# A change to a kernel

A Trainium2 kernel in Tile. Each change is traced through the code before it is run; then its result is given, and at the end why.

## The inputs

From the reference program:

~~~python
D_MODEL = 2048
BATCH = 1
SEQ = 256
DEPTH = 2
N_EVEN = (DEPTH + 1) // 2
N_ODD = DEPTH // 2
A_HEAD_DIM = 64
A_HEADS = D_MODEL // 128
A_KV_HEADS = A_HEADS // 8
A_WIDTH = A_HEADS * A_HEAD_DIM
A_KV_WIDTH = A_KV_HEADS * A_HEAD_DIM
WINDOW = 128
A_BLOCK = 128
ROPE_THETA = 10000.0
B_HEAD_DIM = 128
B_HEADS = (D_MODEL // 2) // B_HEAD_DIM
B_WIDTH = B_HEADS * B_HEAD_DIM
B_CHUNK = 16
LB_FLOOR = 1e-30
C_HEAD_DIM = 128
C_HEADS = D_MODEL // C_HEAD_DIM
C_WIDTH = C_HEADS * C_HEAD_DIM
C_BLOCK = 128
EVEN_SPLITS = [A_WIDTH, A_KV_WIDTH, A_KV_WIDTH, A_WIDTH, B_WIDTH, B_WIDTH, B_WIDTH, B_WIDTH]
EVEN_IN = sum(EVEN_SPLITS)
EVEN_MIX = A_WIDTH + B_WIDTH
ODD_IN = 4 * C_WIDTH
EPS = 1e-6
HEAD_DIM = 128
N_HEADS = D_MODEL // HEAD_DIM
BRANCH_WIDTH = N_HEADS * HEAD_DIM
DSWA_PATTERNS = ((128, 1), (512, 4), (2048, 16))
N_GROUPS = 3
DSWA_QBLOCK = 128
MOBA_BLOCK = 256
MOBA_TOPK = 3
MOBA_QCHUNK = 16
N_MIXERS = 2
N_A = (DEPTH + 1) // 2
N_B = DEPTH // 2
NEG = -1e30
def setup_inputs(seed=0):
    out = dict(first_inputs(seed))
    for name, value in second_inputs(seed + 1).items():
        if name != "x":
            out[name + "_2"] = value
    return out
def setup_inputs(seed=0):
    import zlib
    import numpy as np
    out = dict(_drawn_inputs(seed))
    spreads = {}
    factors = {'ln_even': 4.323,
     'q_norm_a': 8.0,
     'k_norm_a': 8.0,
     'sinks_a': 8.0,
     'g_norm_b': 6.285,
     'ln_odd': 5.235,
     'norm_w_2': 8.0,
     'mod_b_2': 5.685,
     'final_norm_w_2': 2.843}
    for name, (base, spread) in spreads.items():
        noise = np.random.default_rng([zlib.crc32(name.encode()), seed]).standard_normal(out[name].shape)
        drawn = base * np.exp(spread * noise) if base else spread * noise
        out[name] = __import__('jax').numpy.asarray(drawn.astype(out[name].dtype))
    for name, factor in factors.items():
        out[name] = (out[name] * factor).astype(out[name].dtype)
    return out
~~~

## The kernel

This version passes the check below. Parts that the changes do not touch are left out, as marked.

~~~python
from collections import deque
from contextlib import ExitStack
import numpy as np
import concourse.bass as bass
import concourse.tile as tile
from concourse import mybir
from concourse._compat import with_exitstack
F32 = mybir.dt.float32
F32R = mybir.dt.float32r
I32 = mybir.dt.int32
AF = mybir.ActivationFunctionType
ALU = mybir.AluOpType
AX = mybir.AxisListType
D = 2048
NT = 256
NKC = 16
EPS = 1e-6
NEG = -1e30
RAW_B, HI_B, LO_B = 4, 5, 4
PAGE_B, T2_B = 9, 10
C_ID, C_ONE, C_NONE, C_NU, C_LT, C_LE, C_LET, C_GTT, C_COS, C_SIN = (
    0, 128, 256, 384, 512, 640, 768, 896, 1024, 1088)
C_W = 1152
L_W = 1536
def _consts():
    i = np.arange(128)
    cp = np.zeros((128, C_W), np.float32)
# ... lines 28 to 45 left out
        same = (i[:, None] // (2 * m)) == (i[None, :] // (2 * m))
# ... lines 47 to 58 left out
    def __init__(self):
        self.hi = [None] * 4
        self.lo = [None] * 4
class Chunk:
    def __init__(self, w, c0, n, mode="x", bm=False, done=None, done_b=None, kind="in"):
        self.w, self.c0, self.n, self.mode, self.bm = w, c0, n, mode, bm
        self.done, self.done_b, self.kind = done, done_b, kind
        self.ps = None
        self.pieces = []
        self.started = set()
class Raw:
    def __init__(self, kind, src, k, n):
        self.kind, self.src, self.k, self.n = kind, src, k, n
        self.t = None
        self.left = 0
class Piece:
    def __init__(self, raw, k0, nk, n, kc0):
        self.raw, self.k0, self.nk, self.n, self.kc0 = raw, k0, nk, n, kc0
        self.hi = self.lo = None
class ModUnit:
    def __init__(self, raw, part, col, kg, j):
        self.raw, self.part, self.col, self.kg, self.j = raw, part, col, kg, j
@with_exitstack
def two_stacks_kernel(ctx: ExitStack, tc: tile.TileContext, A, out, layers="EODM"):
    nc = tc.nc
    V, S, G, PE = nc.vector, nc.scalar, nc.gpsimd, nc.tensor
    P = lambda **k: ctx.enter_context(tc.tile_pool(**k))
    p_c = P(name="c", bufs=1)
# ... lines 87 to 96 left out
    def page(n="pg"):
        return p_pg.tile([128, 1024], F32, tag="pg", name=n)
    def t2(n="t2"):
        return p_t2.tile([128, 512], F32, tag="t2", name=n)
    def sm(n="sm"):
        return p_sm.tile([128, 16], F32, tag="sm", name=n)
    def bank(n="bk"):
        return p_pb.tile([128, 512], F32, tag="b", name=n)
    def act32r(n):
        return p_act.tile([128, 4, 256], F32R, tag="a", name=n)
    def mm(o, l, r, start=True, stop=True, **k):
        PE.matmul(o, l, r, start=start, stop=stop, skip_group_check=True, **k)
    def tr(o, i):
        PE.transpose(o, i, ident)
    def act(o, i, f, **k):
        S.activation(o, i, f, **k)
    def tt(o, a, b, op):
        V.tensor_tensor(o, a, b, op=op)
    def ts(o, a, s1, s2, op0, op1=None):
        if op1 is None:
            V.tensor_scalar(o, a, s1, None, op0=op0)
        else:
            V.tensor_scalar(o, a, s1, s2, op0=op0, op1=op1)
    def stt(o, a, s, b, op0, op1):
        V.scalar_tensor_tensor(o, a, s, b, op0=op0, op1=op1)
    MUL, ADD, SUB, MAX, MIN = ALU.mult, ALU.add, ALU.subtract, ALU.max, ALU.min
    x = p_c.tile([128, 2, D], F32, name="x")
    cp = p_c.tile([128, C_W], F32, name="cp")
    mh = p_c.tile([128, 16], F32, name="mh")
    cs = p_c.tile([128, 16], F32, name="cs")
    ident = cp[:, C_ID:C_ID + 128]
    ones = cp[:, C_ONE:C_ONE + 128]
    pri, bg = deque(), deque()
    width = [2]
    def adv(g):
        try:
            next(g)
            return True
        except StopIteration:
            return False
    def pump(npri=1):
        for _ in range(npri):
            if pri and not adv(pri[0]):
                pri.popleft()
        for g in list(bg)[:width[0]]:
            if not adv(g):
                bg.remove(g)
    def flush_pri():
        while pri:
            if not adv(pri[0]):
                pri.popleft()
    def flush_until(cond, what):
        n = 0
        while not cond():
            pump()
            n += 1
            assert n < 4000, what
    units = deque()
    raws = deque()
    live_raw = [0]
    n_hi, n_lo = [0], [0]
    hi_ptr = deque()
    def dma_ahead():
        while raws and live_raw[0] < RAW_B:
            r = raws.popleft()
            r.t = p_raw.tile([128, 2048], F32, tag="r", name="raw")
            nc.sync.dma_start(r.t.rearrange("p (k n) -> p k n", n=r.n), r.src)
            live_raw[0] += 1
    def raw_done(r):
        r.left -= 1
        if r.left == 0:
            live_raw[0] -= 1
    def split_hi():
        while hi_ptr and n_hi[0] < HI_B and hi_ptr[0].raw.t is not None:
            p = hi_ptr.popleft()
            p.hi = p_hi.tile([128, 1024], F32R, tag="h", name="whi")
            act(p.hi, p.raw.t[:, p.k0 * p.n:(p.k0 + p.nk) * p.n], AF.Copy)
            n_hi[0] += 1
    def split_lo(maxmod=2):
        nm = 0
        while units:
            u = units[0]
            if u.raw.t is None:
                return
            if isinstance(u, ModUnit):
                if nm >= maxmod:
                    return
                nm += 1
                mod_unit(u)
            else:
                if n_lo[0] >= LO_B or u.hi is None:
                    return
                u.lo = p_lo.tile([128, 1024], F32R, tag="l", name="wlo")
                V.tensor_sub(u.lo, u.raw.t[:, u.k0 * u.n:(u.k0 + u.nk) * u.n], u.hi.bitcast(F32))
                n_lo[0] += 1
            units.popleft()
            raw_done(u.raw)
            dma_ahead()
    def ahead():
        split_hi()
        split_lo()
        dma_ahead()
        split_hi()
    def release(p):
        p.hi = p.lo = None
        n_hi[0] -= 1
        n_lo[0] -= 1
# ... lines 204 to 209 left out
        kc = u.kg * 4 + u.j
# ... lines 211 to 217 left out
    def mod_fin(key):
# ... lines 219 to 225 left out
        bk = bank("mb")
# ... lines 227 to 230 left out
        if col == 3:
# ... lines 232 to 242 left out
            dr = p_dr.tile([D], F32, name=f"mod{i}{p}")
            G.dma_start(dr.rearrange("(a b) -> a b", b=128), r[0:16, 0:128])
            mod_row[part] = dr
    def mod_units(parts):
# ... lines 247 to 257 left out
        return us
    def silu_gen(ps, dst, after=None):
        a = dst
        act(a, ps, AF.Abs)
        yield
        act(a, a, AF.Exp, scale=-1.0)
        yield
        act(a, a, AF.Ln, bias=1.0)
        yield
        stt(a, ps, 0.0, a, MIN, SUB)
        yield
        act(a, a, AF.Exp)
        yield
        tt(a, a, ps, MUL)
        if after is not None:
            after()
    def silu2_gen(ps, dst):
        act(dst, ps, AF.Tanh, scale=0.5)
        yield
        stt(dst, dst, 1.0, ps, ADD, MUL)
    class Norm:
        def __init__(self, s_src, sh_src=None):
            self.s_src, self.sh_src = s_src, sh_src
            self.ss = None
# ... lines 282 to 287 left out
            self.ht = Act()
        def prefetch(self, c0, n):
            t = t2("sb")
            G.dma_start(t[:, 0:n], self.s_src()[c0:c0 + n].partition_broadcast(128))
            self.sb[c0] = t
        def load_shift(self):
            if self.sh_src is not None:
                self.sh = [page("sh"), page("sh")]
                for k in range(2):
                    G.dma_start(self.sh[k], self.sh_src()[k * 1024:(k + 1) * 1024].partition_broadcast(128))
        def chunk(self, c0, n, bs, last=True):
            if self.ss is None:
                self.ss = sm("ss")
                V.memset(self.ss, 0.0)
            q = c0 // 512
            if self.xs[q] is None:
                self.xs[q] = p_act.tile([128, 2, 512], F32, tag="a", name="xs")
            o = c0 - q * 512
            for b in bs:
                j = t2("junk")
                act(j[:, 0:n], x[:, b, c0:c0 + n], AF.Square,
                    accum_out=self.ss[:, b * 8 + self.idx[b]:b * 8 + self.idx[b] + 1])
                self.idx[b] += 1
            sb = self.sb[c0]
            if len(bs) == 2:
                tt(self.xs[q][:, :, o:o + n], x[:, :, c0:c0 + n],
                   sb[:, None, 0:n].to_broadcast([128, 2, n]), MUL)
            else:
                b = bs[0]
                tt(self.xs[q][:, b, o:o + n], x[:, b, c0:c0 + n], sb[:, 0:n], MUL)
        def rstd(self, b):
            r = sm("rstd")
            V.tensor_reduce(r[:, 0:1], self.ss[:, b * 8:b * 8 + 8], axis=AX.X, op=ADD)
            ts(r[:, 0:1], r[:, 0:1], 1.0 / D, EPS, MUL, ADD)
            G.tensor_tensor(r[:, 1:2], r[:, 0:1], mh[:, 0:1], op=ALU.pow)
            self.r[b] = r[:, 1:2]
        def hq(self, b):
            self.h[b] = [page("h"), page("h")]
            for q in range(4):
                o = self.h[b][q // 2][:, (q % 2) * 512:(q % 2) * 512 + 512]
                if self.sh is not None:
                    stt(o, self.xs[q][:, b, :], self.r[b],
                        self.sh[q // 2][:, (q % 2) * 512:(q % 2) * 512 + 512], MUL, ADD)
                else:
                    ts(o, self.xs[q][:, b, :], self.r[b], None, MUL)
        def T(self, b, q, ht):
            if ht.hi[q] is None:
                ht.hi[q] = act32r("hhi")
                ht.lo[q] = act32r("hlo")
            src = self.h[b][q // 2]
            bk = bank("hT")
            for j in range(4):
                c = (q % 2) * 512 + j * 128
                tr(bk[:, j * 128:(j + 1) * 128], src[:, c:c + 128])
            bv = bk.rearrange("p (k t) -> p k t", k=4)
            hi = ht.hi[q][:, :, b * 128:(b + 1) * 128]
            act(hi, bv, AF.Copy)
            V.tensor_sub(ht.lo[q][:, :, b * 128:(b + 1) * 128], bv, hi.bitcast(F32))
    yt = [Act()]
    def yT_gen(pg, q, gate=None):
        Y = yt[0]
        yield
        while gate is not None and not gate():
            yield
        yield
        yv = pg.rearrange("p (b f) -> p b f", b=2)
        Y.hi[q] = hi = act32r("yhi")
        lo = act32r("ylo")
        for k2 in range(2):
            bk = bank("yT")
            for k in range(2):
                for b in range(2):
                    kc = k2 * 2 + k
                    tr(bk[:, (k * 2 + b) * 128:(k * 2 + b + 1) * 128], yv[:, b, kc * 128:(kc + 1) * 128])
            bv = bk.rearrange("p (k t) -> p k t", k=2)
            act(hi[:, k2 * 2:k2 * 2 + 2, :], bv, AF.Copy)
            V.tensor_sub(lo[:, k2 * 2:k2 * 2 + 2, :], bv, hi[:, k2 * 2:k2 * 2 + 2, :].bitcast(F32))
            yield
        Y.lo[q] = lo
    def v3(ps):
        return ps.rearrange("p (b f) -> p b f", b=2)
    def ev_T(ps, scale, dst):
        t = page("qk")
        act(t, ps, AF.Copy, scale=scale)
# ... lines 372 to 386 left out
    def ev_copy(ps, dst):
        t = page("v")
        act(t, ps, AF.Copy)
        dst.append(t.rearrange("p (b f) -> p b f", b=2))
        yield
    def ev_silu(ps, dst):
        t = page("sg")
        yield from silu_gen(ps, t)
        dst.append(t.rearrange("p (b f) -> p b f", b=2))
    def ev_silu2(ps, dst):
        t = page("sg")
        yield from silu2_gen(ps, t)
        dst.append(t.rearrange("p (b f) -> p b f", b=2))
    def layer_E():
        cl = p_c.tile([128, L_W], F32, tag="cl", name="cl")
        nc.sync.dma_start(cl, A["const_e"])
        W = A["w_in_even"][0]
        tb = p_pg.tile([128, 1024], F32, tag="pg", name="ropetab")
        ms = p_t2.tile([128, 512], F32, tag="t2", name="emisc")
# ... lines 406 to 417 left out
        G.dma_start(sinkb, A["sinks_a"][0].partition_broadcast(128))
        G.dma_start(gn, A["g_norm_b"][0].partition_broadcast(128))
        G.dma_start(lbt, A["lower_bounds"][0].rearrange("(h p) -> p h", p=128))
        cos = cp[:, C_COS:C_COS + 64].rearrange("p (b f) -> p b f", b=2)
        sin = cp[:, C_SIN:C_SIN + 64].rearrange("p (b f) -> p b f", b=2)
        tabs = []
        def setup():
            for k, (w, sc) in enumerate([(qw, 0.125), (kw, 1.0)]):
                Ct = tb[:, k * 256:k * 256 + 128].rearrange("p (b f) -> p b f", b=2)
                St = tb[:, k * 256 + 128:k * 256 + 256].rearrange("p (b f) -> p b f", b=2)
                w1 = w[:, None, 0:32].to_broadcast([128, 2, 32])
                w2 = w[:, None, 32:64].to_broadcast([128, 2, 32])
                stt(Ct[:, :, 0:32], cos, sc, w1, MUL, MUL)
                stt(Ct[:, :, 32:64], cos, sc, w2, MUL, MUL)
                stt(St[:, :, 0:32], sin, -sc, w2, MUL, MUL)
                stt(St[:, :, 32:64], sin, sc, w1, MUL, MUL)
                tabs.append((Ct, St))
            tt(lb, lbt, lbt, SUB)
            act(lb, lb, AF.Exp)
            V.reciprocal(colA, lb)
            tt(lb, lb, colA, MUL)
            tt(lb, lb, lb, SUB)
            ts(col1, lb, -1.0, 1.0, MUL, ADD)
            ts(colA, lb, 1e-30, None, MAX)
            tt(colk, lb, colA, SUB)
            act(colC, col1, AF.Ln)
            act(colA, colA, AF.Ln, scale=float(2.0 ** 60))
            ts(colA, colA, float(60 * np.log(2.0)), None, SUB)
            tt(colCA, colC, colA, SUB)
        st = {}
        def rope(src, H, tab, outp):
# ... lines 449 to 454 left out
            yield
            r = sm("rq")
            V.tensor_reduce(r[:, 0:2 * H], sq[:, 0:2 * n].rearrange("p (g d) -> p g d", d=64), axis=AX.X, op=ADD)
            ts(r[:, 0:2 * H], r[:, 0:2 * H], 1.0 / 64, EPS, MUL, ADD)
            r2 = sm("rq2")
            G.tensor_tensor(r2[:, 0:2 * H], r[:, 0:2 * H], mh[:, 0:2 * H], op=ALU.pow)
            yield
            q4 = sq[:, 0:2 * n].rearrange("p (b h d) -> p b h d", b=2, d=64)
            rb = r2[:, 0:2 * H].rearrange("p (b h) -> p b h", b=2)
            tt(q4, s4, rb[:, :, :, None].to_broadcast([128, 2, H, 64]), MUL)
            yield
            t = page("rt")
            t4 = t[:, 0:2 * n].rearrange("p (b h d) -> p b h d", b=2, d=64)
            bc = lambda a, w: a[:, :, None, :].to_broadcast([128, 2, H, w])
            tt(t4[:, :, :, 0:32], q4[:, :, :, 32:64], bc(St[:, :, 0:32], 32), MUL)
            tt(t4[:, :, :, 32:64], q4[:, :, :, 0:32], bc(St[:, :, 32:64], 32), MUL)
            yield
            tt(q4, q4, bc(Ct, 64), MUL)
            yield
            tt(outp, q4, t4, ADD)
        def ev_kv(ps):
            pv = v3(ps)
            st["v"] = va = t2("va").rearrange("p (b f) -> p b f", b=2)[:, :, 0:128]
            act(va, pv[:, :, 128:256], AF.Copy)
            kz = page("kz").rearrange("p (v z t) -> p v z t", v=2, z=2)
            G.memset(kz, 0.0)
            akr = t2("akr").rearrange("p (b v z d) -> p b v z d", b=2, v=2, z=2)
            yield from rope(pv[:, :, 0:128], 2, tabs[1], akr[:, :, :, 0, :])
            for b in range(2):
                V.tensor_copy(akr[:, b, :, 1, :], akr[:, b, :, 0, :])
            yield
            bk = bank("kT")
            for v in range(2):
                for b in range(2):
                    tr(bk[:, (v * 2 + b) * 128:(v * 2 + b + 1) * 128],
                       akr[:, b, v, :, :].rearrange("p z d -> p (z d)"))
            bv = bk.rearrange("p (v t) -> p v t", v=2)
            act(kz[0:64, :, 0, :], bv[0:64], AF.Copy)
            V.tensor_copy(kz[64:128, :, 1, :], bv[64:128])
            st["kz"] = kz
            yield
        def ev_q(ps, c):
            aqr = page("aqr")
            yield from rope(v3(ps), 8, tabs[0], aqr.rearrange("p (b h d) -> p b h d", b=2, d=64))
            yield
            yield
            qT = page("aqT").rearrange("p (k t) -> p k t", k=4)
            av = aqr.rearrange("p (b f) -> p b f", b=2)
            for b in range(2):
                bk = bank("aqT")
                for k in range(4):
                    tr(bk[:, k * 128:(k + 1) * 128], av[:, b, k * 128:(k + 1) * 128])
                act(qT[:, :, b * 128:(b + 1) * 128], bk.rearrange("p (k t) -> p k t", k=4), AF.Copy)
                yield
            st["q", c] = qT
        def ev_g(ps, c):
            t = page("ag")
            yield from silu_gen(ps, t)
            st["g", c] = t.rearrange("p (b f) -> p b f", b=2)
            st["y", c] = page("ya").rearrange("p (b f) -> p b f", b=2)
            st["ny", c] = 0
            for p in range(4):
                bg.append(pair(c, p))
        def pair(c, p):
            qT, kz, va, sg, y = st["q", c], st["kz"], st["v"], st["g", c], st["y", c]
            X, Yb = bank("X"), bank("Y")
            for b in range(2):
                mm(X[:, b * 256:(b + 1) * 256], qT[:, p, b * 128:(b + 1) * 128],
                   kz[:, c, :, b * 128:(b + 1) * 128])
            mm(Yb[:, 0:256], qT[:, p, 128:256], kz[:, c, :, 0:128])
            s = t2("s")
            G.memset(s[:, 0:256], NEG)
            act(s[:, 256:512], Yb[:, 0:256], AF.Copy)
            s4 = s.rearrange("p (g j) -> p g j", g=4)
            yield
            V.copy_predicated(s4, cp[:, None, C_LE:C_LE + 128].bitcast(I32).to_broadcast([128, 4, 128]),
                              X.rearrange("p (g j) -> p g j", g=4))
            m = sm("m")
            V.tensor_reduce(m[:, 0:4], s4, axis=AX.X, op=MAX)
            h0 = c * 8 + p * 2
            snk = sinkb[:, None, h0:h0 + 2].to_broadcast([128, 2, 2])
            m22 = m[:, 0:4].rearrange("p (b z) -> p b z", b=2)
            tt(m22, m22, snk, MAX)
            ts(m[:, 4:8], m[:, 0:4], -1.0, None, MUL)
            tt(m[:, 8:12].rearrange("p (b z) -> p b z", b=2), snk, m22, SUB)
            yield
            l = sm("l")
            for k in range(4):
                act(s4[:, k, :], s4[:, k, :], AF.Exp, bias=m[:, 4 + k:5 + k], accum_out=l[:, k:k + 1])
            act(l[:, 8:12], m[:, 8:12], AF.Exp)
            yield
            tt(l[:, 0:4], l[:, 0:4], l[:, 8:12], ADD)
            V.reciprocal(l[:, 4:8], l[:, 0:4])
            yield
            bk = bank("pT")
            for k in range(4):
                tr(bk[:, k * 128:(k + 1) * 128], s4[:, k, :])
            pT = page("pT")
            act(pT[:, 0:256], bk[:, 0:256], AF.Copy)
            b2 = bk[:, 256:512].rearrange("p (z i) -> p z i", z=2)
            for o, cm in ((256, C_LET), (512, C_GTT)):
                tt(pT[:, o:o + 256].rearrange("p (z i) -> p z i", z=2), b2,
                   cp[:, None, cm:cm + 128].to_broadcast([128, 2, 128]), MUL)
            yield
            yield
            ob = bank("oA")
            v0, v1 = va[:, 0, c * 64:c * 64 + 64], va[:, 1, c * 64:c * 64 + 64]
            for z in range(2):
                mm(ob[:, z * 64:z * 64 + 64], pT[:, z * 128:(z + 1) * 128], v0)
                mm(ob[:, 128 + z * 64:192 + z * 64], pT[:, 256 + z * 128:384 + z * 128], v1, stop=False)
                mm(ob[:, 128 + z * 64:192 + z * 64], pT[:, 512 + z * 128:640 + z * 128], v0, start=False)
            yield
            o = s
            tt(o[:, 0:256].rearrange("p (g d) -> p g d", g=4), ob[:, 0:256].rearrange("p (g d) -> p g d", g=4),
               l[:, 4:8, None].to_broadcast([128, 4, 64]), MUL)
            tt(y[:, :, p * 128:(p + 1) * 128], o[:, 0:256].rearrange("p (b f) -> p b f", b=2),
               sg[:, :, p * 128:(p + 1) * 128], MUL)
            st["ny", c] += 1
            if st["ny", c] == 4:
                bg.appendleft(yT_gen(st.pop(("y", c)).rearrange("p b f -> p (b f)"), c))
                st.pop(("q", c)), st.pop(("g", c))
        def ev_f(ps, hf):
            a, b1, n = page("fa"), page("fb"), page("fn")
            act(a, ps, AF.Abs)
            yield
            act(a, a, AF.Exp, scale=-1.0)
            yield
            act(a, a, AF.Ln, bias=1.0)
            yield
            stt(b1, ps, 0.0, a, MIN, SUB)
            stt(n, ps, 0.0, a, MAX, ADD)
            yield
            act(n, n, AF.Exp, scale=-1.0)
            for h in range(4):
                c = hf * 4 + h
                act(a[:, h * 256:(h + 1) * 256], b1[:, h * 256:(h + 1) * 256], AF.Abs, bias=colCA[:, c:c + 1])
            yield
            act(a, a, AF.Exp, scale=-1.0)
            for h in range(4):
                c = hf * 4 + h
                w = slice(h * 256, (h + 1) * 256)
                ts(n[:, w], n[:, w], col1[:, c:c + 1], colk[:, c:c + 1], MUL, ADD)
                ts(b1[:, w], b1[:, w], colC[:, c:c + 1], colA[:, c:c + 1], ADD, MAX)
            yield
            act(a, a, AF.Ln, bias=1.0)
            yield
            tt(b1, b1, a, ADD)
            st["lf", hf], st["k", hf] = b1, n
        def ev_bq(ps, hf):
            t = page("bq")
            yield from silu_gen(ps, t)
            st["bq", hf] = t
            bg.append(levels(hf))
        def ev_bi(ps, hf):
            t = page("bi")
            act(t, ps, AF.Copy)
            st["bi", hf] = t.rearrange("p (b f) -> p b f", b=2)
            yield
        def ev_bg(ps, hf):
            t = page("bg")
            yield from silu_gen(ps, t)
            t4 = t.rearrange("p (g d) -> p g d", d=128)
            tt(t4, t4, gn[:, None, :].to_broadcast([128, 8, 128]), MUL)
            st["bg", hf] = t.rearrange("p (b f) -> p b f", b=2)
        def levels(hf):
# ... lines 620 to 634 left out
            def expo(l):
                m = 1 << l
                E = page("E")
# ... lines 638 to 665 left out
            E = expo(0)
# ... lines 667 to 669 left out
            for l in range(1, 8):
# ... lines 671 to 674 left out
                E = En
# ... lines 676 to 695 left out
            yield
            r = sm("rB")
            for b in range(2):
                sq = t2("sqB")
                act(sq, os_[b], AF.Square)
                V.tensor_reduce(r[:, b * 4:b * 4 + 4], h4(sq), axis=AX.X, op=ADD)
            ts(r[:, 0:8], r[:, 0:8], 1.0 / 128, EPS, MUL, ADD)
            r2 = sm("rB2")
            G.tensor_tensor(r2[:, 0:8], r[:, 0:8], mh[:, 0:8], op=ALU.pow)
            while ("bg", hf) not in st:
                yield
            yield
            sg = st.pop(("bg", hf))
            y = page("yb")
            yv = y.rearrange("p (b f) -> p b f", b=2)
            for b in range(2):
                tt(h4(os_[b]), h4(os_[b]), r2[:, b * 4:b * 4 + 4, None].to_broadcast([128, 4, 128]), MUL)
                tt(yv[:, b, :], os_[b], sg[:, b, :], MUL)
            bg.appendleft(yT_gen(y, 2 + hf, gate=late))
            yield
        ch = []
        c = lambda c0, n, f, mode="x", bm=False: ch.append(Chunk(W, c0, n, mode, bm, done=f))
        c(1024, 256, lambda ps: pri.append(ev_kv(ps)), bm=True)
        for k in range(2):
            c(512 * k, 512, lambda ps, k=k: pri.append(ev_q(ps, k)))
            c(1280 + 512 * k, 512, lambda ps, k=k: pri.append(ev_g(ps, k)))
        for k in range(2):
            c(3328 + 512 * k, 512, lambda ps, k=k: pri.append(ev_f(ps, k)), "w")
            c(2304 + 512 * k, 512, lambda ps, k=k: pri.append(ev_bq(ps, k)), "w")
            c(4352 + 512 * k, 512, lambda ps, k=k: pri.append(ev_bi(ps, k)))
            c(5376 + 512 * k, 512, lambda ps, k=k: pri.append(ev_bg(ps, k)))
        return ch, setup
    def layer_O():
        W = A["w_in_odd"][0]
        def head(st, h):
            qT, kT, v, sg, y = st["q"][0], st["k"][0], st["v"][0], st["g"], st["y"]
            z = bank("z")
            mm(z[:, 0:256], kT[:, h, 0:128], qT[:, h, :])
            mm(z[:, 256:384], kT[:, h, 128:256], qT[:, h, 128:256])
            a = t2("oa")[:, 0:384]
            z = z[:, 0:384]
            act(a, z, AF.Abs)
            act(a, a, AF.Exp, scale=-1.0)
            act(a, a, AF.Ln, bias=1.0)
            yield
            nl = t2("onl")[:, 0:384]
            ls = t2("ols")[:, 0:384]
            stt(nl, z, 0.0, a, MAX, ADD)
            stt(ls, z, 0.0, a, MIN, SUB)
            dg = lambda t: t.rearrange("p (a b) -> p a b", b=128)[:, 0:3:2, :]
            lt = cp[:, None, C_LT:C_LT + 128].to_broadcast([128, 2, 128])
            tt(dg(nl), dg(nl), lt, MUL)
            yield
            yield
            rc = bank("rc")
            nu, no = cp[:, C_NU:C_NU + 128], cp[:, C_NONE:C_NONE + 128]
            mm(rc[:, 0:256], nu, nl[:, 0:256], stop=False)
            mm(rc[:, 128:256], no, nl[:, 256:384], start=False)
            mm(rc[:, 256:384], nu, nl[:, 256:384], start=False)
            tt(ls, ls, rc[:, 0:384], ADD)
            act(ls, ls, AF.Exp)
            yield
            tt(dg(ls), dg(ls), lt, MUL)
            yield
            yield
            while not st["g"]:
                yield
            o = bank("oO")
            vh = lambda b: v[:, b, h * 128:(h + 1) * 128]
            mm(o[:, 0:128], ls[:, 0:128], vh(0))
            mm(o[:, 128:256], ls[:, 128:256], vh(0), stop=False)
            mm(o[:, 128:256], ls[:, 256:384], vh(1), start=False)
            tt(y[:, :, h * 128:(h + 1) * 128], o[:, 0:256].rearrange("p (b f) -> p b f", b=2),
               st["g"][0][:, :, h * 128:(h + 1) * 128], MUL)
            st["n"] += 1
            if st["n"] == 4:
                bg.appendleft(yT_gen(st["yp"], st["i"], gate=late if st["i"] >= 2 else None))
                st.clear()
            yield
        def start(st):
            st["yp"] = page("yO")
            st["y"] = st["yp"].rearrange("p (b f) -> p b f", b=2)
            for h in range(4):
                bg.append(head(st, h))
        def then(gen, f):
            yield from gen
            f()
        ch = []
# ... lines 784 to 800 left out
    def layer_DM(which):
        W = A["a_w_in_2"][0] if which == "D" else A["b_w_in_2"][0]
        NG = 3 if which == "D" else 1
        cl_h = []
        def setup():
            if which == "D" or "D" not in layers:
                t = p_c.tile([128, L_W], F32, tag="cl", name="cld")
                nc.sync.dma_start(t, A["const_d"])
                cl_h.append(t)
                dm_const[:] = [t]
            else:
                cl_h.append(dm_const[0])
# ... lines 813 to 885 left out
        def then(gen, f):
            yield from gen
            f()
        ch = []
# ... lines 890 to 903 left out
    late_flag = [False]
    def late():
        return late_flag[0]
    def out_chunks(w, gate, nxt):
        ch = []
        for c0, n in ((0, 512), (512, 512), (1024, 512), (1536, 256), (1792, 256)):
            bm = c0 == 1792
            def evac(ps, bs, c0=c0, n=n, bm=bm):
                pv = v3(ps)[:, :, 0:n]
                gb = gates.pop(c0) if gate is not None and bs[-1] == 1 else gates.get(c0)
                if gate is not None:
                    if len(bs) == 2:
                        tmp = page("gx").rearrange("p (b f) -> p b f", b=2)[:, :, 0:n]
                        tt(tmp, pv, gb[:, None, 0:n].to_broadcast([128, 2, n]), MUL)
                        yield
                        tt(x[:, :, c0:c0 + n], x[:, :, c0:c0 + n], tmp, ADD)
                    else:
                        b = bs[0]
                        tmp = t2("gx")[:, 0:n]
                        tt(tmp, pv[:, b, :], gb[:, 0:n], MUL)
                        tt(x[:, b, c0:c0 + n], x[:, b, c0:c0 + n], tmp, ADD)
                else:
                    if len(bs) == 2:
                        tt(x[:, :, c0:c0 + n], x[:, :, c0:c0 + n], pv, ADD)
                    else:
                        b = bs[0]
                        tt(x[:, b, c0:c0 + n], x[:, b, c0:c0 + n], pv[:, b, :], ADD)
                if not bm:
                    yield
                nxt.chunk(c0, n, bs)
                if bm:
                    nxt.rstd(bs[0])
                    if final[0]:
                        store(nxt, bs[0])
                    else:
                        nxt.hq(bs[0])
            k = Chunk(w, c0, n, "x", bm, kind="out")
            k.evac = evac
            if bm:
                def done_b(ps, b, evac=evac):
                    flush_pri()
                    for _ in evac(ps, [b]):
                        pass
                k.done_b = done_b
                k.done = lambda ps: None
            else:
                k.done = lambda ps, evac=evac: pri.append(evac(ps, [0, 1]))
            ch.append(k)
        return ch
    final = [False]
    gates = {}
    def store(nn, b):
        ov = out[0].rearrange("(b p) f -> p b f", p=128)
        for q in range(4):
            o = t2("fo")
            ts(o, nn.xs[q][:, b, :], nn.r[b], None, MUL)
            nc.sync.dma_start(ov[:, b, q * 512:(q + 1) * 512], o)
    def make_pieces(c):
        wv = c.w.rearrange("(k p) n -> p k n", p=128)
        rk = 4 if c.n == 512 else 8
        for r0 in range(0, NKC, rk):
            r = Raw("w", wv[:, r0:r0 + rk, c.c0:c.c0 + c.n], rk, c.n)
            r.left = 2
            for j in range(2):
                c.pieces.append(Piece(r, j * rk // 2, rk // 2, c.n, r0 + j * rk // 2))
        return c.pieces
    lay = {"E": layer_E, "O": layer_O, "D": lambda: layer_DM("D"), "M": lambda: layer_DM("M")}
    row = lambda k: (lambda: mod_row[k])
    norm_of = {
        "E": lambda: Norm(lambda: A["ln_even"][0]),
        "O": lambda: Norm(lambda: A["ln_odd"][0]),
        "D": lambda: Norm(row((0, 1)), row((0, 0))),
# ... lines 976 to 978 left out
    w_out = {"E": A["w_out_even"][0], "O": A["w_out_odd"][0], "D": A["a_w_out_2"][0], "M": A["b_w_out_2"][0]}
    gate_of = {"E": None, "O": None, "D": (0, 2), "M": (1, 2)}
    mods = {"E": [(0, 1)], "O": [(0, 0)], "D": [(0, 2), (1, 1), (1, 0)], "M": [(1, 2)]}
    with tc.manual_schedule():
        S.preload_act_table_set("natural_log_exp_and_others")
        V.memset(mh, -0.5)
        norm = norm_of[layers[0]]()
        nc.sync.dma_start(cp, A["const_p"])
        xv = A["x"][0].rearrange("(b p) f -> p b f", p=128)
        for b in range(2):
            for k in range(2):
                nc.sync.dma_start(x[:, b, k * 1024:(k + 1) * 1024], xv[:, b, k * 1024:(k + 1) * 1024])
        for c0 in range(0, D, 512):
            norm.prefetch(c0, 512)
        G.dma_start(cs, A["c_2"][0].rearrange("(p k) -> p k", k=16))
        plans = []
        norms = [norm] + [norm_of[l]() for l in layers[1:]] + [norm_of["F"]()]
        for li, l in enumerate(layers):
            ch, setup = lay[l]()
            oc = out_chunks(w_out[l], gate_of[l], norms[li + 1])
            ws = []
            for c in ch:
                ws += make_pieces(c)
            mu = mod_units(mods[l]) if set(layers) & set("DM") else []
            seq, k = [], 0
            span = max(1, len(ws) - 16)
            for j, p in enumerate(ws):
                seq.append(p)
                while k < len(mu) and 16 + k * (span - 16) / len(mu) <= j:
                    seq.append(mu[k])
                    k += 1
            seq += mu[k:]
            po = [make_pieces(c) for c in oc]
            oseq = po[0][:6] + po[1][:6] + po[0][6:] + po[1][6:] + po[2] + po[3] + po[4]
            seq += oseq
            plans.append((l, ch, setup, oc, po))
            seen = set()
            for u in seq:
                units.append(u)
                if isinstance(u, Piece):
                    hi_ptr.append(u)
                if id(u.raw) not in seen:
                    seen.add(id(u.raw))
                    raws.append(u.raw)
        e1, e2 = sm("c1"), sm("c2")
        act(e1, cs, AF.Abs)
        act(e1, e1, AF.Exp, scale=-1.0)
        act(e1, e1, AF.Ln, bias=1.0)
        stt(e2, cs, 0.0, e1, MIN, SUB)
        act(e2, e2, AF.Exp)
        tt(cs, cs, e2, MUL)
        dma_ahead()
        for b in range(2):
            for c0 in range(0, D, 512):
                norm.chunk(c0, 512, [b])
            norm.rstd(b)
            norm.hq(b)
        norm.sb.clear()
        ahead()
        ht = Act()
        def mm_step(c, p, bs, act_, kcs=None):
            flush_until(lambda: (split_hi(), split_lo(), dma_ahead(), p.lo is not None)[-1], "split")
            if c.ps is None:
                c.ps = c.join.ps if getattr(c, "join", None) is not None else \
                    p_ps.tile([128, 1024], F32, tag="m", name="ps")
                c.off = 256 if getattr(c, "join", None) is not None else 0
            hi = p.hi.rearrange("p (k n) -> p k n", n=p.n)
            lo = p.lo.rearrange("p (k n) -> p k n", n=p.n)
            for k in range(p.nk):
                kc = p.kc0 + k
                ah, al = act_.hi[kc // 4][:, kc % 4, :], act_.lo[kc // 4][:, kc % 4, :]
                if c.mode == "x":
                    pv = c.ps.rearrange("p (b f) -> p b f", b=2)
                    for b in bs:
                        o = pv[:, b, c.off:c.off + c.n]
                        w = slice(b * 128, (b + 1) * 128)
                        st_ = kc == 0
                        mm(o, ah[:, w], hi[:, k, :], start=st_, stop=False)
                        mm(o, ah[:, w], lo[:, k, :], start=False, stop=False)
                        mm(o, al[:, w], hi[:, k, :], start=False, stop=kc == NKC - 1)
                else:
                    pv = c.ps.rearrange("p (f t) -> p f t", f=4)
                    for f in range(4):
                        w = slice(f * 128, (f + 1) * 128)
                        st_ = kc == 0 and f % 2 == 0
                        mm(pv[:, f, :], hi[:, k, w], ah, start=st_, stop=False)
                        mm(pv[:, f, :], hi[:, k, w], al, start=False, stop=False)
                        mm(pv[:, f, :], lo[:, k, w], ah, start=False, stop=kc == NKC - 1)
        for li, (l, ch, setup, oc, po) in enumerate(plans):
            norm, nxt = norms[li], norms[li + 1]
            width[0] = 3 if l == "E" else 2
            yt[0] = Act()
            late_flag[0] = False
            if setup is not None:
                setup()
            for ci, c in enumerate(ch):
                if c.bm:
                    ht = norm.ht
                    if li == 0:
                        for q in range(3):
                            norm.T(0, q, ht)
                    hooks = {(0, 0): [(0, 3)], (0, 3): [(1, 0)], (1, 0): [(1, 1)], (1, 1): [(1, 2)], (1, 2): [(1, 3)]}
                    for b in range(2):
                        for j, p in enumerate(c.pieces):
                            for tb_, tq in hooks.get((b, j), []):
                                norm.T(tb_, tq, ht)
                            mm_step(c, p, [b], ht)
                            if b == 1:
                                release(p)
                            ahead()
                            pump()
                    norm.h.clear()
                    norm.sh = None
                    norm.xs = None
                else:
                    for j, p in enumerate(c.pieces):
                        mm_step(c, p, [0, 1], ht)
                        release(p)
                        if ci == len(ch) - 1:
                            q = p.kc0 // 4
                            if p.kc0 + p.nk == (q + 1) * 4:
                                ht.hi[q] = ht.lo[q] = None
                                if q == 1:
                                    late_flag[0] = True
                        ahead()
                        pump()
                c.done(c.ps)
                c.ps = None if getattr(ch[min(ci + 1, len(ch) - 1)], "join", None) is not c else c.ps
            for c in ch:
                c.ps = None
            late_flag[0] = True
            final[0] = li == len(plans) - 1
            nxt_loaded = set()
            def prefetch(c):
                if gate_of[l] is not None:
                    t = t2("gate")
                    G.dma_start(t[:, 0:c.n], mod_row[gate_of[l]][c.c0:c.c0 + c.n].partition_broadcast(128))
                    gates[c.c0] = t
                nxt.prefetch(c.c0, c.n)
            def need(q):
                flush_until(lambda: yt[0].lo[q] is not None, f"y{q}")
            def run(c, ps_, bs=(0, 1), rel=True):
                for p in ps_:
                    need(p.kc0 // 4)
                    mm_step(c, p, bs, yt[0])
                    if rel:
                        release(p)
                    ahead()
                    pump()
            prefetch(oc[0])
            prefetch(oc[1])
            run(oc[0], po[0][:6])
            run(oc[1], po[1][:6])
            run(oc[0], po[0][6:])
            oc[0].done(oc[0].ps)
            oc[0].ps = None
            prefetch(oc[2])
            run(oc[1], po[1][6:])
            oc[1].done(oc[1].ps)
            oc[1].ps = None
            prefetch(oc[3])
            flush_until(lambda: not bg, "bg")
            run(oc[2], po[2])
            oc[2].done(oc[2].ps)
            oc[2].ps = None
            prefetch(oc[4])
            nxt.load_shift()
            run(oc[3], po[3])
            oc[3].done(oc[3].ps)
            oc[3].ps = None
            run(oc[4], po[4], [0], rel=False)
            oc[4].done_b(oc[4].ps, 0)
            for q in range(4):
                run(oc[4], po[4][q:q + 1], [1])
                yt[0].hi[q] = yt[0].lo[q] = None
                if q > 0 and not final[0]:
                    nxt.T(0, q - 1, nxt.ht)
            oc[4].done_b(oc[4].ps, 1)
            oc[4].ps = None
            nxt.sb.clear()
            gates.clear()
_INS = ['x', 'ln_even', 'w_in_even', 'q_norm_a', 'k_norm_a', 'sinks_a', 'lower_bounds', 'g_norm_b', 'w_out_even',
        'ln_odd', 'w_in_odd', 'w_out_odd', 'c_2', 'norm_w_2', 'mod_w_2', 'mod_b_2', 'a_w_in_2', 'a_w_out_2',
        'b_w_in_2', 'b_w_out_2', 'final_norm_w_2']
def kernel(**inputs):
    import concourse.bacc as _bacc
    import concourse.tile as _tile
    from concourse import mybir as _mybir
    from concourse.bass_utils import run_bass_kernel_spmd as _run
    nc = _bacc.Bacc("TRN2", target_bir_lowering=False, num_devices=1)
    arrays, aps = {}, {}
    src = {n: np.ascontiguousarray(inputs[n]) for n in _INS}
    src["const_p"], src["const_e"], src["const_d"] = _consts()
    for name, a in src.items():
        arrays[f"in_{name}_dram"] = a
        aps[name] = nc.dram_tensor(f"in_{name}_dram", a.shape, _mybir.dt.from_np(a.dtype), kind="ExternalInput").ap()
    o = nc.dram_tensor("out_0_dram", (1, NT, D), F32, kind="ExternalOutput").ap()
# ... lines 1176 to 1180 left out
~~~

## The check

Each version is built for the chip and then run in the instruction-level simulator with its race detector on. The run must end, and the outputs must be finite and agree with the reference within bounds. A version can fail by a data race, a semaphore race, a deadlock, NaN or inf, wrong values, a read of memory that it has not written, or a refusal by the build. The simulator fills memory that was never written with NaN and refuses most reads of bytes that still belong to an earlier tile. Tile gives a tile its slot at its first write; tiles of one tag take their slots in the order in which the code first writes them, while other ready work may be reordered; a deadlock over slots is found when the kernel is built.

## Change 1, to the kernel above

~~~diff
--- before.py
+++ after.py
@@ -124,6 +124,7 @@
     cp = p_c.tile([128, C_W], F32, name="cp")
     mh = p_c.tile([128, 16], F32, name="mh")
     cs = p_c.tile([128, 16], F32, name="cs")
+    x1 = p_c.tile([1, 128], F32, name="x1")
     ident = cp[:, C_ID:C_ID + 128]
     ones = cp[:, C_ONE:C_ONE + 128]
     pri, bg = deque(), deque()
@@ -156,8 +157,8 @@
     live_raw = [0]
     n_hi, n_lo = [0], [0]
     hi_ptr = deque()
-    def dma_ahead():
-        while raws and live_raw[0] < RAW_B:
+    def dma_ahead(most=RAW_B):
+        while raws and live_raw[0] < most:
             r = raws.popleft()
             r.t = p_raw.tile([128, 2048], F32, tag="r", name="raw")
             nc.sync.dma_start(r.t.rearrange("p (k n) -> p k n", n=r.n), r.src)
@@ -421,7 +422,7 @@
         cos = cp[:, C_COS:C_COS + 64].rearrange("p (b f) -> p b f", b=2)
         sin = cp[:, C_SIN:C_SIN + 64].rearrange("p (b f) -> p b f", b=2)
         tabs = []
-        def setup():
+        def prepare():
             for k, (w, sc) in enumerate([(qw, 0.125), (kw, 1.0)]):
                 Ct = tb[:, k * 256:k * 256 + 128].rearrange("p (b f) -> p b f", b=2)
                 St = tb[:, k * 256 + 128:k * 256 + 256].rearrange("p (b f) -> p b f", b=2)
@@ -473,6 +474,8 @@
             yield
             tt(outp, q4, t4, ADD)
         def ev_kv(ps):
+            prepare()
+            yield
             pv = v3(ps)
             st["v"] = va = t2("va").rearrange("p (b f) -> p b f", b=2)[:, :, 0:128]
             act(va, pv[:, :, 128:256], AF.Copy)
@@ -507,16 +510,20 @@
                 act(qT[:, :, b * 128:(b + 1) * 128], bk.rearrange("p (k t) -> p k t", k=4), AF.Copy)
                 yield
             st["q", c] = qT
-        def ev_g(ps, c):
-            t = page("ag")
-            yield from silu_gen(ps, t)
-            st["g", c] = t.rearrange("p (b f) -> p b f", b=2)
             st["y", c] = page("ya").rearrange("p (b f) -> p b f", b=2)
             st["ny", c] = 0
             for p in range(4):
                 bg.append(pair(c, p))
+        def ev_g(ps, c):
+            t = page("ag")
+            yield from silu_gen(ps, t)
+            while st["ny", c] < 4:
+                yield
+            y = st.pop(("y", c)).rearrange("p b f -> p (b f)")
+            tt(y, y, t, MUL)
+            bg.appendleft(yT_gen(y, c, gate=late))
         def pair(c, p):
-            qT, kz, va, sg, y = st["q", c], st["kz"], st["v"], st["g", c], st["y", c]
+            qT, kz, va, y = st["q", c], st["kz"], st["v"], st["y", c]
             X, Yb = bank("X"), bank("Y")
             for b in range(2):
                 mm(X[:, b * 256:(b + 1) * 256], qT[:, p, b * 128:(b + 1) * 128],
@@ -564,15 +571,13 @@
                 mm(ob[:, 128 + z * 64:192 + z * 64], pT[:, 256 + z * 128:384 + z * 128], v1, stop=False)
                 mm(ob[:, 128 + z * 64:192 + z * 64], pT[:, 512 + z * 128:640 + z * 128], v0, start=False)
             yield
-            o = s
-            tt(o[:, 0:256].rearrange("p (g d) -> p g d", g=4), ob[:, 0:256].rearrange("p (g d) -> p g d", g=4),
-               l[:, 4:8, None].to_broadcast([128, 4, 64]), MUL)
-            tt(y[:, :, p * 128:(p + 1) * 128], o[:, 0:256].rearrange("p (b f) -> p b f", b=2),
-               sg[:, :, p * 128:(p + 1) * 128], MUL)
+            for b in range(2):
+                tt(y[:, b, p * 128:(p + 1) * 128].rearrange("p (z d) -> p z d", z=2),
+                   ob[:, b * 128:(b + 1) * 128].rearrange("p (z d) -> p z d", z=2),
+                   l[:, 4 + 2 * b:6 + 2 * b, None].to_broadcast([128, 2, 64]), MUL)
             st["ny", c] += 1
             if st["ny", c] == 4:
-                bg.appendleft(yT_gen(st.pop(("y", c)).rearrange("p b f -> p (b f)"), c))
-                st.pop(("q", c)), st.pop(("g", c))
+                st.pop(("q", c))
         def ev_f(ps, hf):
             a, b1, n = page("fa"), page("fb"), page("fn")
             act(a, ps, AF.Abs)
@@ -711,20 +716,21 @@
             for b in range(2):
                 tt(h4(os_[b]), h4(os_[b]), r2[:, b * 4:b * 4 + 4, None].to_broadcast([128, 4, 128]), MUL)
                 tt(yv[:, b, :], os_[b], sg[:, b, :], MUL)
-            bg.appendleft(yT_gen(y, 2 + hf, gate=late))
+            bg.appendleft(yT_gen(y, 2 + hf, gate=None))
             yield
         ch = []
         c = lambda c0, n, f, mode="x", bm=False: ch.append(Chunk(W, c0, n, mode, bm, done=f))
         c(1024, 256, lambda ps: pri.append(ev_kv(ps)), bm=True)
-        for k in range(2):
-            c(512 * k, 512, lambda ps, k=k: pri.append(ev_q(ps, k)))
-            c(1280 + 512 * k, 512, lambda ps, k=k: pri.append(ev_g(ps, k)))
         for k in range(2):
             c(3328 + 512 * k, 512, lambda ps, k=k: pri.append(ev_f(ps, k)), "w")
             c(2304 + 512 * k, 512, lambda ps, k=k: pri.append(ev_bq(ps, k)), "w")
             c(4352 + 512 * k, 512, lambda ps, k=k: pri.append(ev_bi(ps, k)))
             c(5376 + 512 * k, 512, lambda ps, k=k: pri.append(ev_bg(ps, k)))
-        return ch, setup
+        for k in range(2):
+            c(512 * k, 512, lambda ps, k=k: pri.append(ev_q(ps, k)))
+        for k in range(2):
+            c(1280 + 512 * k, 512, lambda ps, k=k: pri.append(ev_g(ps, k)))
+        return ch, None
     def layer_O():
         W = A["w_in_odd"][0]
         def head(st, h):
@@ -958,14 +964,17 @@
             o = t2("fo")
             ts(o, nn.xs[q][:, b, :], nn.r[b], None, MUL)
             nc.sync.dma_start(ov[:, b, q * 512:(q + 1) * 512], o)
-    def make_pieces(c):
+    korder = {"E": (2, 3, 0, 1), "O": (0, 1, 2, 3), "D": (0, 1, 2, 3), "M": (0, 1, 2, 3)}
+    def make_pieces(c, order=(0, 1, 2, 3)):
         wv = c.w.rearrange("(k p) n -> p k n", p=128)
         rk = 4 if c.n == 512 else 8
-        for r0 in range(0, NKC, rk):
+        starts = [q * 4 for q in order] if rk == 4 else [order[0] // 2 * 8, order[2] // 2 * 8]
+        for r0 in starts:
             r = Raw("w", wv[:, r0:r0 + rk, c.c0:c.c0 + c.n], rk, c.n)
             r.left = 2
             for j in range(2):
                 c.pieces.append(Piece(r, j * rk // 2, rk // 2, c.n, r0 + j * rk // 2))
+        c.k_first, c.k_last = c.pieces[0].kc0, c.pieces[-1].kc0 + c.pieces[-1].nk - 1
         return c.pieces
     lay = {"E": layer_E, "O": layer_O, "D": lambda: layer_DM("D"), "M": lambda: layer_DM("M")}
     row = lambda k: (lambda: mod_row[k])
@@ -982,17 +991,12 @@
     with tc.manual_schedule():
         S.preload_act_table_set("natural_log_exp_and_others")
         V.memset(mh, -0.5)
-        norm = norm_of[layers[0]]()
-        nc.sync.dma_start(cp, A["const_p"])
         xv = A["x"][0].rearrange("(b p) f -> p b f", p=128)
-        for b in range(2):
+        def load_x(b):
             for k in range(2):
                 nc.sync.dma_start(x[:, b, k * 1024:(k + 1) * 1024], xv[:, b, k * 1024:(k + 1) * 1024])
-        for c0 in range(0, D, 512):
-            norm.prefetch(c0, 512)
-        G.dma_start(cs, A["c_2"][0].rearrange("(p k) -> p k", k=16))
         plans = []
-        norms = [norm] + [norm_of[l]() for l in layers[1:]] + [norm_of["F"]()]
+        norms = [norm_of[l]() for l in layers] + [norm_of["F"]()]
         for li, l in enumerate(layers):
             ch, setup = lay[l]()
             oc = out_chunks(w_out[l], gate_of[l], norms[li + 1])
@@ -1008,7 +1012,7 @@
                     seq.append(mu[k])
                     k += 1
             seq += mu[k:]
-            po = [make_pieces(c) for c in oc]
+            po = [make_pieces(c, korder[l]) for c in oc]
             oseq = po[0][:6] + po[1][:6] + po[0][6:] + po[1][6:] + po[2] + po[3] + po[4]
             seq += oseq
             plans.append((l, ch, setup, oc, po))
@@ -1020,25 +1024,46 @@
                 if id(u.raw) not in seen:
                     seen.add(id(u.raw))
                     raws.append(u.raw)
-        e1, e2 = sm("c1"), sm("c2")
-        act(e1, cs, AF.Abs)
-        act(e1, e1, AF.Exp, scale=-1.0)
-        act(e1, e1, AF.Ln, bias=1.0)
-        stt(e2, cs, 0.0, e1, MIN, SUB)
-        act(e2, e2, AF.Exp)
-        tt(cs, cs, e2, MUL)
+        def silu_c():
+            G.dma_start(cs, A["c_2"][0].rearrange("(p k) -> p k", k=16))
+            yield
+            e1, e2 = sm("c1"), sm("c2")
+            act(e1, cs, AF.Abs)
+            act(e1, e1, AF.Exp, scale=-1.0)
+            act(e1, e1, AF.Ln, bias=1.0)
+            yield
+            stt(e2, cs, 0.0, e1, MIN, SUB)
+            act(e2, e2, AF.Exp)
+            yield
+            tt(cs, cs, e2, MUL)
+        norm = norms[0]
+        lnr = [page("lnr"), page("lnr")]
+        for k in range(2):
+            S.dma_start(lnr[k][0:1, :], norm.s_src()[k * 1024:(k + 1) * 1024].unsqueeze(0))
+        load_x(0)
+        nc.sync.dma_start(cp, A["const_p"])
+        dma_ahead(1)
+        load_x(1)
         dma_ahead()
+        V.memset(x1, 1.0)
+        for q in range(4):
+            norm.sb[q * 512] = bk = bank("lnb")
+            mm(bk, x1, lnr[q // 2][0:1, (q % 2) * 512:(q % 2) * 512 + 512])
         for b in range(2):
             for c0 in range(0, D, 512):
                 norm.chunk(c0, 512, [b])
             norm.rstd(b)
             norm.hq(b)
+            if b == 0:
+                split_hi()
+                split_lo()
         norm.sb.clear()
-        ahead()
-        ht = Act()
+        del lnr
         def mm_step(c, p, bs, act_, kcs=None):
             flush_until(lambda: (split_hi(), split_lo(), dma_ahead(), p.lo is not None)[-1], "split")
             if c.ps is None:
+                while len(pri) > 1 and getattr(c, "join", None) is None:
+                    pump()
                 c.ps = c.join.ps if getattr(c, "join", None) is not None else \
                     p_ps.tile([128, 1024], F32, tag="m", name="ps")
                 c.off = 256 if getattr(c, "join", None) is not None else 0
@@ -1052,18 +1077,18 @@
                     for b in bs:
                         o = pv[:, b, c.off:c.off + c.n]
                         w = slice(b * 128, (b + 1) * 128)
-                        st_ = kc == 0
+                        st_ = kc == c.k_first
                         mm(o, ah[:, w], hi[:, k, :], start=st_, stop=False)
                         mm(o, ah[:, w], lo[:, k, :], start=False, stop=False)
-                        mm(o, al[:, w], hi[:, k, :], start=False, stop=kc == NKC - 1)
+                        mm(o, al[:, w], hi[:, k, :], start=False, stop=kc == c.k_last)
                 else:
                     pv = c.ps.rearrange("p (f t) -> p f t", f=4)
                     for f in range(4):
                         w = slice(f * 128, (f + 1) * 128)
-                        st_ = kc == 0 and f % 2 == 0
+                        st_ = kc == c.k_first and f % 2 == 0
                         mm(pv[:, f, :], hi[:, k, w], ah, start=st_, stop=False)
                         mm(pv[:, f, :], hi[:, k, w], al, start=False, stop=False)
-                        mm(pv[:, f, :], lo[:, k, w], ah, start=False, stop=kc == NKC - 1)
+                        mm(pv[:, f, :], lo[:, k, w], ah, start=False, stop=kc == c.k_last)
         for li, (l, ch, setup, oc, po) in enumerate(plans):
             norm, nxt = norms[li], norms[li + 1]
             width[0] = 3 if l == "E" else 2
@@ -1103,6 +1128,8 @@
                         ahead()
                         pump()
                 c.done(c.ps)
+                if li == 0 and ci == 0:
+                    bg.append(silu_c())
                 c.ps = None if getattr(ch[min(ci + 1, len(ch) - 1)], "join", None) is not c else c.ps
             for c in ch:
                 c.ps = None
@@ -1150,7 +1177,8 @@
             oc[4].done_b(oc[4].ps, 0)
             for q in range(4):
                 run(oc[4], po[4][q:q + 1], [1])
-                yt[0].hi[q] = yt[0].lo[q] = None
+                yq = korder[l][q]
+                yt[0].hi[yq] = yt[0].lo[yq] = None
                 if q > 0 and not final[0]:
                     nxt.T(0, q - 1, nxt.ht)
             oc[4].done_b(oc[4].ps, 1)
~~~

### Trace

1. The hunks in order.
 - `x1` [1,128] joins `p_c`, and `dma_ahead` takes a limit.
 - E's `setup` becomes `prepare`, run inside `ev_kv`.
 - `ev_q` creates `ya` and the pairs. `ev_g` multiplies the whole page afterwards, and `pair` writes unscaled-by-gate `y`.
 - `levels` loses its `late` gate, while y0 and y1 gain it.
 - Chunk order becomes kv, the f/bq/bi/bg pairs, q0, q1, g0, g1.
 - `make_pieces` takes a k order with `k_first`/`k_last`.
 - The startup broadcast goes through `lnr` pages (tag `pg`) and four `lnb` banks (tag `b`). `silu_c` becomes a background generator.
 - `mm_step` pumps while `len(pri) > 1`, and the last loop frees `korder[l][q]`.

2. Startup broadcast: are the operands legal and written? `V.memset(x1, 1.0)` and two `S.dma_start(lnr[k][0:1, :], ...)` come before `mm(bk, x1, lnr[...])`. K=1, M=128, N=512 fp32 is 2048 bytes, one bank. Default `start=True` overwrites all 512 columns. The multiply in `chunk` has `x` in SBUF and `sb` in PSUM, so one PSUM input, as the Trainium skill's PSUM page requires of VectorE. The keys 0, 512, 1024, 1536 match `self.sb[c0]`. Each product is 1.0 times the weight with one term. Closed on values.

3. Are four `b` banks available together? The pool lines are left out. `norm.T` asks for a bank only after both `chunk` loops, so nothing but `lnb` holds that tag at startup. The pools would need four `b` slots; an m tile takes two banks, so two m tiles and four b tiles make eight. The count cannot be confirmed from the printed lines.

4. `cs`: is it read before silu is finished? Chunk 0 has 4 pieces, then `bg.append(silu_c())`. Mod units enter the sequence only from j=16. `LO_B` = 4 keeps lo pieces within four of the releases, so the first mod unit needs about 13 releases, nine pumps after chunk 0. `silu_c` ends on its fourth advance, and it is first in `bg` with width 3. The DMA write, ACT reads and final `tt` are traced in that order. Closed.

5. `prepare`: `tabs` and the columns. It runs on the first advance of `ev_kv`, before `rope(..., tabs[1], ...)`. `ev_f` and `ev_q` follow in the FIFO `pri`, so `colA`, `colCA` and `tabs[0]` exist by then. `plans` carries None and the loop tests `setup is not None`. The removed `ht = Act()` is covered by `ht = norm.ht` in the first chunk, which is `bm`.

6. k order. A 512-wide E output has starts 8, 12, 0, 4, and pieces 8, 10, 12, 14, 0, 2, 4, 6. `k_first`=8, `k_last`=6+2-1=7. A 256-wide one has starts `[2//2*8, 0//2*8]` = 8, 0 and pieces 8, 12, 0, 4; first 8, last 7. Start is set on the first matmul of each bank in b, and every later one adds. Activation index `kc // 4` and weight rows `r0 + ...` use the same kc. In w mode `f % 2 == 0` at `k_first`=0 is unchanged. The freeing order 2, 3, 0, 1 equals piece order in `po[4]`. Closed.

7. The new attention output. `ob` column b*128+z*64 holds query block b, head z. `l[:, 4+2b:6+2b]` holds the reciprocals for g=2b+z. The destination `y[:, b, p*128:...]` splits as z, d. `ev_g` later does `tt(y, y, t, MUL)`; both pages are (b f) with f=512, and `ny` reaches 4 only after four writes of 128 columns each. The product equals the old one. `pair` captures `st["y", c]` at its first advance, before any pop.

8. Can `ev_g` loop for ever? `while st["ny", c] < 4` sits in `pri`, and `pump` advances three `bg` entries too. `flush_pri` alone would spin, but it is called only from `done_b` of oc[4]. By then `need(0)` and `need(1)` have required `Y.lo` of both, and those come from `yT_gen` appended by `ev_g`. Both generators have ended. The new `while len(pri) > 1` also uses `pump`. At the start of g1, `pri` is at most `[ev_q(1), ev_g(0)]`; only `ev_q(1)` must end. At oc[0], `ev_g(0)` must end, which needs pairs(0), which sit in `bg`. Could a late-gated `yT_gen` block them? It only yields, taking one of three places, and `late_flag` is True there.

9. m slots if there are two. At oc[0], only `ev_g(1)` may still hold a ps. oc[1] opens after six pieces, hence at least six pumps. `silu_gen` ends its ps reads on the sixth advance (Abs, Exp, Ln, stt, Exp, tt). So g1's ps has its last read emitted before oc[1] writes. Tight but closed. Other chunk starts have one pending reader plus the new tile.

10. Tag `a`. ht holds 8 tiles. Ungated y2 and y3 add 4, making 12, the number the old ungated y0 and y1 also reached with ht live. `late` comes true in g1 after q=1, when ht 0 and 1 (4 tiles) have had their last reads, so y0 and y1 take those. Next-norm `xs` needs 4 after ht 2 and 3 go. In the last loop two y tiles are freed per trip, and T takes two from q=1. Closed.

11. Tag `pg`, 9 slots. Lives are now longer: `ropetab` until `ev_q(1)`, `kz` until the last pair. Around `ev_f(1)` these are 2, fa/fb/fn are 3, and whatever `levels(0)` still holds of lf, k, bq, bi, bg, S and E pages is added. If `levels(0)` were mid-way, that is 5 plus up to 8, above 9, and the build could find a slot cycle. `levels(0)` is appended about six pumps into bi0 and then gets the rest of bi0, bg0 and the f1 chunk, roughly 19 steps, with no pairs competing. The body of `levels` is left out, so whether it has ended cannot be settled. The same question arises for `levels(1)` beside `aqr`, `rt`, `aqT` and `ya`. This stays the open risk.

12. Tag `t2`, 10 slots: `va` now lives through E, while startup no longer takes four `sb` tiles. One more long-lived tile beside `emisc` and the temporaries of `levels`; not settled by the printed lines. Space grows by 512 bytes for `x1`; the total cannot be formed with the pool lines left out.

13. Weighing. Values, accumulation flags, generator waits and act slots close. No access escapes Tile's tracking, so races are unlikely. The riskiest new access is the first write of pages such as `fa` in `ev_f(1)` or `aqr` in `ev_q(0)` with `ropetab` and `kz` still live; if anything fails it is a slot deadlock at build. The line bounding it is the new `while len(pri) > 1`, which gives `bg` extra advances. No certain fault was found, so a pass is forecast with that reserve.

Verdict before the run: it passes the check (chance of passing: 70 in 100).

### Result

The version passed the check.

## Why change 1 passed

A near version deadlocked:

~~~text
DeadlockException: Deadlock detected!
Tile ps_922 (needed by I-923, InstMatmult from kernel.py::108) is waiting for a slot of tag 'm' of pool 'ps' (bufs=2); all of that tag's slots are held by ps_384, ps_664.
Tile whi_935 (needed by I-936, InstActivation from kernel.py::112) is waiting for a slot of tag 'h' of pool 'whi' (bufs=5); all of that tag's slots are held by whi_784, whi_817, whi_849, whi_884, whi_914.
Tile wlo_937 (needed by I-938, InstTensorTensor from kernel.py::191) is waiting for a slot of tag 'l' of pool 'wlo' (bufs=4); all of that tag's slots are held by wlo_819, wlo_851, wlo_886, wlo_916.
[cut]
~~~

From that version to this one:

~~~diff
--- before.py
+++ after.py
@@ -1063,4 +1063,6 @@
             flush_until(lambda: (split_hi(), split_lo(), dma_ahead(), p.lo is not None)[-1], "split")
             if c.ps is None:
+                while len(pri) > 1 and getattr(c, "join", None) is None:
+                    pump()
                 c.ps = c.join.ps if getattr(c, "join", None) is not None else \
                     p_ps.tile([128, 1024], F32, tag="m", name="ps")
@@ -1128,5 +1130,5 @@
                 c.done(c.ps)
                 if li == 0 and ci == 0:
-                    pri.append(silu_c())
+                    bg.append(silu_c())
                 c.ps = None if getattr(ch[min(ci + 1, len(ch) - 1)], "join", None) is not c else c.ps
             for c in ch:
~~~

The tight place is the `m` tag, which the message gives `bufs=2`. Each input chunk's end in layer E appends an evacuation to the FIFO `pri`, and each `pump()` advances, of that queue, only `pri[0]`.

In the near version `pri` was `ev_kv`, `silu_c`, `ev_f(0)` when the bq chunk began. The printed yields give `ev_kv` nine advances. Eight fall in the first f chunk. The eight pumps of the bq chunk then go one to `ev_kv`, four to `silu_c` and three to `ev_f(0)`. Its last reads of `ps`, the two `stt` lines, come on its fourth advance, so the next chunk's first matmul was written ahead of them. Likely `ps_384` is the f tile, `ps_664` the bq tile and `ps_922` the bi tile: the id gaps of 280 and 258 fit two chunks of 192 matmuls each.

The passing version puts `silu_c` in `bg`, and `while len(pri) > 1` pumps until only the newest evacuation remains before a new `ps`. At the bi chunk `ev_f(0)` has therefore ended. Either edit alone appears to clear this spot; neither alone was run. The deciding rule is that, with every engine's order fixed by `tc.manual_schedule()`, a slot does not come free for the next tile's first write if its holder's last reads are written behind work that waits on that write.

On a chip. No chip run of this version is shown, and a pass in the simulator leaves that open.

The trace in hindsight. The forecast was right. Step 9 decided it: "Other chunk starts have one pending reader plus the new tile" is true, but it does not quote `while len(pri) > 1` as the reason, nor count `ev_kv` and `ev_f(0)`. Step 13 credits that line to page slots, while the near run, which lacks both it and the move of `silu_c`, deadlocks on `m`. 

Step 9's assumption of two `m` slots is confirmed by the message. The pass settles, for the build and simulator, the four `b` banks of step 3, the `pg` pages of step 11 and the `t2` tiles and space of step 12. Steps 3, 11 and 12 rested on left-out pool lines or the left-out body of `levels`.

To carry over. When chunks are reordered or work is added to a FIFO of evacuation generators, count the advances up to each generator's last PSUM read and compare them with the pumps before the chunk that reuses its slot.
